# A change to a kernel

A Trainium2 kernel in raw Bass. Each change is traced through the code before it is run; then its result is given, and at the end why.

## The inputs

From the reference program:

~~~python
D_MODEL = 1024
BATCH = 1
SEQ = 1024
DEPTH = 1
DEC_BATCH = 1
DEC_SEQ = 64
PAST_LEN = 2048
CHUNK = 64
D_MIX = D_MODEL
POOL_WIDTH = D_MIX // 2
POOL_WINDOWS = (2, 4, 8, 16)
N_POOL_GROUPS = len(POOL_WINDOWS)
POOL_GROUP_W = POOL_WIDTH // N_POOL_GROUPS
POOL_HIST = max(POOL_WINDOWS) - 1
HEAD_DIM = 64
N_HEADS = (D_MIX - POOL_WIDTH) // HEAD_DIM
N_KV_HEADS = 2
GQ = N_HEADS // N_KV_HEADS
ATTN_WIDTH = N_HEADS * HEAD_DIM
KV_WIDTH = N_KV_HEADS * HEAD_DIM
IN_WIDTH = POOL_WIDTH + ATTN_WIDTH + 2 * KV_WIDTH
WINDOW = 128
PREV_CHUNKS = WINDOW // CHUNK
N_EXPERTS = 64
TOP_K = 6
N_EXPERT_GROUPS = 8
TOPK_GROUPS = 4
D_EXPERT = 256
D_SHARED = 256
ROUTED_SCALE = 2.5
EXPERT_BLOCK = 128
NORM_EPS = 1e-6
kernel_name = 'streaming_pool_swa_sink_moe'
_drawn_inputs = setup_inputs
def setup_inputs(seed: int = 0) -> dict:
    key = jax.random.key(seed)
    ks = jax.random.split(key, 24)
    def nrm(k, shape, scale):
        return jax.random.normal(k, shape, jnp.float32) * scale
    kv_rows = min(WINDOW, PAST_LEN)
    return {
        'x_prompt': nrm(ks[0], (BATCH, SEQ, D_MODEL), 1.0),
        'x_sample': nrm(ks[1], (DEC_BATCH, DEC_SEQ, D_MODEL), 1.0),
        'c_prompt': nrm(ks[2], (BATCH, D_MODEL), 1.0),
        'c_sample': nrm(ks[3], (DEC_BATCH, D_MODEL), 1.0),
        'state_pool': nrm(ks[4], (DEPTH, DEC_BATCH, POOL_HIST, POOL_WIDTH), 1.0),
        'cache_k': nrm(ks[5], (DEPTH, DEC_BATCH, kv_rows, N_KV_HEADS, HEAD_DIM), 1.0),
        'cache_v': nrm(ks[6], (DEPTH, DEC_BATCH, kv_rows, N_KV_HEADS, HEAD_DIM), 1.0),
        'w_ada': nrm(ks[7], (DEPTH, D_MODEL, 6 * D_MODEL), 0.5 * D_MODEL ** -0.5),
        'b_ada': nrm(ks[8], (DEPTH, 6 * D_MODEL), 0.02),
        'norm_gains': 1.0 + nrm(ks[9], (DEPTH, 4, D_MODEL), 0.05),
        'w_in': nrm(ks[10], (DEPTH, D_MODEL, IN_WIDTH), D_MODEL ** -0.5),
        'w_pool': nrm(ks[11], (DEPTH, N_POOL_GROUPS, POOL_GROUP_W, POOL_GROUP_W), POOL_GROUP_W ** -0.5),
        'pool_scale': 1.0 + nrm(ks[12], (DEPTH, POOL_WIDTH), 0.05),
        'attn_sinks': nrm(ks[13], (DEPTH, N_HEADS), 0.5),
        'w_out': nrm(ks[14], (DEPTH, D_MIX, D_MODEL), D_MIX ** -0.5),
        'w_router': nrm(ks[15], (DEPTH, D_MODEL, N_EXPERTS), D_MODEL ** -0.5),
        'router_bias': nrm(ks[16], (DEPTH, N_EXPERTS), 0.01),
        'w_gate': nrm(ks[17], (DEPTH, N_EXPERTS, D_MODEL, D_EXPERT), D_MODEL ** -0.5),
        'w_up': nrm(ks[18], (DEPTH, N_EXPERTS, D_MODEL, D_EXPERT), D_MODEL ** -0.5),
        'w_down': nrm(ks[19], (DEPTH, N_EXPERTS, D_EXPERT, D_MODEL), D_EXPERT ** -0.5),
        'ws_gate': nrm(ks[20], (DEPTH, D_MODEL, D_SHARED), D_MODEL ** -0.5),
        'ws_up': nrm(ks[21], (DEPTH, D_MODEL, D_SHARED), D_MODEL ** -0.5),
        'ws_down': nrm(ks[22], (DEPTH, D_SHARED, D_MODEL), D_SHARED ** -0.5),
    }
def setup_inputs(seed=0):
    import zlib
    import numpy as np
    out = dict(_drawn_inputs(seed))
    spreads = {}
    factors = {'attn_sinks': 8.0}
    for name, (base, spread) in spreads.items():
        noise = np.random.default_rng([zlib.crc32(name.encode()), seed]).standard_normal(out[name].shape)
        drawn = base * np.exp(spread * noise) if base else spread * noise
        out[name] = __import__('jax').numpy.asarray(drawn.astype(out[name].dtype))
    for name, factor in factors.items():
        out[name] = (out[name] * factor).astype(out[name].dtype)
    return out
~~~

## The kernel

This version passes the check below. Parts that the changes do not touch are left out, as marked.

~~~python
from contextlib import ExitStack
import concourse.bass as bass
from concourse import mybir
F32 = mybir.dt.float32
F32R = mybir.dt.float32r
BF16 = mybir.dt.bfloat16
I32 = mybir.dt.int32
U32 = mybir.dt.uint32
ALU = mybir.AluOpType
ACT = mybir.ActivationFunctionType
AX = mybir.AxisListType
P = 128
D = 1024
KD = D // P
SEQ, DEC = 1024, 64
N = SEQ + DEC
NT = -(-N // P)
ROWS = [min(P, N - P * t) for t in range(NT)]
# ... lines 19 to 22 left out
HIST = max(WINDOWS) - 1
HD = 64
# ... lines 25 to 28 left out
NE, TOPK, EG, TOPG = 64, 6, 8, 4
DE = 256
KF = DE // P
SCALE_R = 2.5
# ... lines 33 to 40 stand in the diff
PIECES = 4
WSLOT = KD * 2 * DE + KF * D
# ... lines 43 to 47 left out
for _c in range(2, SEQ // CHUNK):
    CHUNKS.append((64 * _c, 64 * (_c - 2), 192, "odd" if _c % 2 else "v", (_c - 2) // 2))
CHUNKS.append((SEQ, SEQ, 192, "v", SEQ // P))
def build(nc, x_prompt, x_sample, c_prompt, c_sample, state_pool, cache_k, cache_v, w_ada, b_ada,
# ... lines 52 to 54 left out
    with ExitStack() as ctx:
        def sb(name, shape, dt=F32):
            return ctx.enter_context(nc.sbuf_tensor(name, shape, dt))
        def sem(name):
            return ctx.enter_context(nc.semaphore(name))
        h2_rows = nc.dram_tensor("h2_rows", (N, D), F32, kind="Internal").ap()
        x1_rows = nc.dram_tensor("x1_rows", (N, D), F32, kind="Internal").ap()
        y_acc = nc.dram_tensor("y_acc", (N + P, D), F32, kind="Internal").ap()
        BIG, TR, XS, RW = RING * WSLOT, KD * N, NT * D, 4 * 2 * D
        arena = sb("arena", [P, BIG + TR + XS + RW])
        big = arena[:, 0:BIG]
        tr = arena[:, BIG:BIG + TR]
        xs = arena[:, BIG + TR:BIG + TR + XS]
        rowsb = arena[:, BIG + TR + XS:BIG + TR + XS + RW].rearrange("p (a c n) -> p a c n", a=4, c=2)
        def f32r_at(name, where, n):
            return nc.alloc_sbuf_tensor_at(name, [P, n], F32R, offset=SBUF_AT + 4 * where)
        lor = f32r_at("lo_ring", 0, BIG)
        hi_gu = f32r_at("hi_gate_up", BIG + TR, (HIS - 1) * WSLOT + 2 * KD * DE)
        hi_dn = f32r_at("hi_down", BIG + TR + 2 * KD * DE, (HIS - 1) * WSLOT + KF * D)
        MAT = KD * DE
        raw = [nc.alloc_sbuf_tensor_at(f"raw{m}", [P, (RING - 1) * WSLOT + MAT], F32, offset=SBUF_AT + 4 * MAT * m)
               for m in range(3)]
        assert WSLOT == 3 * MAT
        colv = sb("colv", [P, 100])
        sil = sb("sil", [P, KD, 2])
        mods = sb("mods", [P, 2 * KD, 2])
        a1 = sb("a1", [P, KD, 2])
        ident = sb("ident", [P, P])
        ones = sb("ones", [P, P])
        onesb = sb("onesb", [P, P], BF16)
        triub = sb("triub", [P, P], BF16)
        iota1 = sb("iota1", [P, P])
        base = sb("base", [P, TAB])
        padcol = sb("padcol", [P, 1])
        prow = sb("prow", [P, 1])
        iotae = sb("iotae", [P, NE])
        lower8 = sb("lower8", [P, EG, EG])
        rec = sb("rec", [P, 16])
        ss = sb("ss", [P, NT])
        rstd = sb("rstd", [P, NT])
        ss1 = sb("ss1", [P, NT])
        r1 = sb("r1", [P, NT])
        ss2 = sb("ss2", [P, NT])
        r2 = sb("r2", [P, NT])
        ss3 = sb("ss3", [P, NT])
        r3 = sb("r3", [P, NT])
        sink = sb("sink", [P, NJ])
        wrt = sb("wrt", [P, KD, NE])
# ... lines 103 to 111 stand in the diff
        lasti = sb("lasti", [1, NE], I32)
# ... lines 113 to 127 stand in the diff
               (at(0, KD * 512), at(WSLOT + KD * INW, KD * 512), at(WSLOT + KD * INW + KD * 512, KD * 512),
                tr_at(0, KD * 512))]
        q = at(0, NJ * N).rearrange("p (j n) -> p j n", j=NJ)
        kT = at(NJ * N, KL)
# ... lines 132 to 139 left out
        assert sF + 4 * D <= 3 * WSLOT and vat + 10 * KV <= 3 * WSLOT and NJ * N + KL <= WSLOT
        u = at(3 * WSLOT, NG * UL).rearrange("p (g n) -> p g n", g=NG)
        vodd = at(3 * WSLOT + NG * UL, 8 * KV).rearrange("p (t n) -> p t n", n=KV)
        assert NG * UL + 8 * KV <= WSLOT
        wpool = at(vat + 10 * KV, NG * P).rearrange("p (g n) -> p g n", g=NG)
        assert vat + 10 * KV + NG * P <= 3 * WSLOT
        at_g = [2 * WSLOT]
        Xh, Xl = f32r_tiles("Xh", sF + 2 * D, KD), f32r_tiles("Xl", sF + 3 * D, KD)
        aTsh, aTsl = f32r_tiles("aTsh", BIG + TR + WSLOT, KF), f32r_tiles("aTsl", BIG + TR + WSLOT + DE, KF)
        def g_buf(n):
            at_g[0] += n
            assert at_g[0] <= sF + 2 * D
            return at(at_g[0] - n, n)
        shy = [g_buf(D), g_buf(D)]
        sgs, ups, acts = g_buf(DE), g_buf(DE), g_buf(DE)
        actTs = g_buf(KF * P).rearrange("p (k n) -> p k n", k=KF)
# ... lines 156 to 161 left out
        assert WSLOT + 3 * D <= XS
# ... lines 163 to 166 left out
        def s_buf(n):
            at_s[0] += n
            assert at_s[0] <= NT * D
# ... lines 170 to 209 left out
        def pair(b):
            return ps[:, b:b + 2, :].rearrange("p b n -> p (b n)")
# ... lines 212 to 242 left out
        uz_s = sem("uz_s")
# ... lines 244 to 305 left out
        lo_gu = sem("lo_gu")
        lo_d = sem("lo_d")
# ... lines 308 to 314 stand in the diff
        gu_mm = sem("gu_mm")
        silu_s = sem("silu_s")
# ... lines 317 to 320 left out
        slot_col = sem("slot_col")
        dn_mm = sem("dn_mm")
        yw_s = sem("yw_s")
        added = sem("added")
# ... lines 325 to 330 left out
        def chained(eng, s):
            n = [0]
            def link(ins):
                n[0] += 1
                ins.then_inc(s, 1)
                eng.wait_ge(s, n[0])
# ... lines 337 to 361 left out
        def evac_group(eng, n, kind, c, a, n_):
            src = bank(n % 4)
            def copy(out, in_):
                return eng.activation(out, in_, ACT.Copy)
# ... lines 366 to 369 left out
            if kind == "pool":
                out, sc = hT[:, c, a:a + n_], colv[:, 96 + c:97 + c]
                return eng.activation(out, src[:, 0:n_], ACT.Copy, scale=sc)
# ... lines 373 to 380 left out
        def raw_of(e, m):
            return raw[m][:, bass.ds((e & (RING - 1)) * WSLOT, MAT)]
        def lo_of(e, m, n=1):
            return lor[:, bass.ds((e & (RING - 1)) * WSLOT + m * MAT, n * MAT)]
        def hi_of(e, m, n=1):
            if m == 2:
                return hi_dn[:, bass.ds((e & (HIS - 1)) * WSLOT, MAT)]
            return hi_gu[:, bass.ds((e & (HIS - 1)) * WSLOT + m * MAT, n * MAT)]
        def split_rest(eng, e, m):
            return eng.tensor_tensor(lo_of(e, m), raw_of(e, m), hi_of(e, m).bitcast(F32), ALU.subtract)
# ... lines 391 to 394 left out
        def sh_lo(m):
            return lor[:, 3 * WSLOT + m * MAT:3 * WSLOT + (m + 1) * MAT]
# ... lines 397 to 409 stand in the diff
            sp.dma_start(stg[0:48, :], b_ada[0].rearrange("(r n) -> r n", n=P)).then_inc(small_in, 16)
            sp.dma_start(stg[48:80, :], norm_gains[0].rearrange("g (r n) -> (g r) n", n=P)).then_inc(small_in, 16)
# ... lines 412 to 416 left out
            for t in range(6):
                sp.dma_start(xb[t][0:ROWS[t], :], rows_of(x_prompt, x_sample, t)).then_inc(x_in[t], 16)
# ... lines 419 to 422 left out
            for t in range(6, NT):
                sp.wait_ge(ht_mm, t - 5)
                sp.dma_start(xb[t - 6][0:ROWS[t], :], rows_of(x_prompt, x_sample, t)).then_inc(x_in[t], 16)
# ... lines 426 to 448 left out
            def load_gate_up(g, s):
                for m, v in enumerate((gate_v, up_v)):
                    src = v.rearrange("(g s) p n -> s g p n", s=RING)[s, bass.ds(g, 1)].rearrange("a p n -> (a p) n")
                    sp.dma_start(raw_at(m, s), src).then_inc(gu_slot[s], 16)
            def load_down(g, s):
                src = down_v.rearrange("(g s) p k n -> s g p k n", s=RING)[s, bass.ds(g, 1)].rearrange("a p k n -> (a p) k n")
                sp.dma_start(raw_at(2, s).rearrange("p (k n) -> p k n", k=KF), src).then_inc(dn_slot[s], 16)
# ... lines 456 to 460 left out
            for t in range(3):
                sp.dma_start(xf(t)[0:ROWS[t], :], rows_of(x_prompt, x_sample, t)).then_inc(x_in[t], 16)
            sp.dma_start(raw_at(0, 3), ws_gate[0].rearrange("(p k) n -> p (k n)", k=KD)).then_inc(wsh_s, 16)
            sp.dma_start(raw_at(1, 3), ws_up[0].rearrange("(p k) n -> p (k n)", k=KD)).then_inc(wsh_s, 16)
            sp.dma_start(raw_at(2, 3).rearrange("p (k n) -> p k n", k=KF), ws_down[0].rearrange("(k p) n -> p k n", p=P)).then_inc(wsh_s, 16)
            load_expert(0, 0)
            for t in range(NT):
                sp.wait_ge(x1_s, t + 1)
                sp.dma_start(x1_rows[P * t:P * t + ROWS[t], :], xf(t)[0:ROWS[t], :]).then_inc(x1_st[t % 3], 16)
                if 1 <= t < NT - 2:
# ... lines 471 to 473 left out
                    sp.dma_start(xf(u_)[0:ROWS[u_], :], rows_of(x_prompt, x_sample, u_)).then_inc(x_in[u_], 16)
                sp.wait_ge(h2_s, t + 1)
                sp.dma_start(h2_rows[P * t:P * t + ROWS[t], :], h2p[t % 2][0:ROWS[t], :]).then_inc(h2_st[t % 2], 16)
# ... lines 477 to 482 left out
            for t in range(NT):
                sp.wait_ge(shy_s, t + 1)
                sp.dma_start(y_acc[P * t:P * t + ROWS[t], :], shy[t % 2][0:ROWS[t], :]).then_inc(shy_st[t % 2], 16)
# ... lines 486 to 498 left out
            with sp.Fori(1, NE // RING) as g:
                for s in range(RING):
                    last_of = sp.value_load(lasti[0:1, :].rearrange("a (g s) -> a s g", s=RING)[:, s, bass.ds(g - 1, 1)],
                                            min_val=0, max_val=MAX_TILES - 1)
# ... lines 503 to 515 left out
            for t in range(NT):
                if D * t % WSLOT == 0:
                    e = NE - RING + D * t // WSLOT
                    last_of = sp.value_load(lasti[0:1, e:e + 1], min_val=e, max_val=MAX_TILES - 1)
# ... lines 520 to 526 stand in the diff
                sp.wait_ge(fin_s[t % 2], t // 2 + 1)
                sp.dma_start(rows_of(y_prompt, y_sample, t), x1_t(t)[0:ROWS[t], :]).then_inc(stored, 16)
            sp.wait_ge(stored, 16 * (2 + NT))
            sp.wait_ge(pool_st, 32)
        @block.gpsimd
        def _(pool):
# ... lines 533 to 535 left out
            pool.dma_start(rbias[:, :], router_bias[0:1, :].to_broadcast([P, NE])).then_inc(misc_in, 16)
            pool.dma_start(wrt[:, :, :].rearrange("p k n -> p (k n)"), w_router[0].rearrange("(p k) n -> p (k n)", k=KD)).then_inc(misc_in, 16)
            pool.dma_start(stin[:, :], state_pool[0, 0]).then_inc(misc_in, 16)
# ... lines 539 to 545 stand in the diff
            pool.memset(ones[:, :], 1.0)
            pool.memset(onesb[:, :], 1.0)
# ... lines 548 to 552 left out
            pool.iota(base[:, :], [[P, TAB]], base=0, channel_multiplier=0, **low)
            pool.iota(padcol[:, :], [[0, 1]], base=N + 1, channel_multiplier=1, **low)
# ... lines 555 to 560 left out
            pool.memset(wtab[:, :], 0.0).then_inc(const_pool, 1)
            pool.wait_ge(const_pool, 2)
            pool.wait_ge(ada_mm, 4)
            pool.memset(u[:, :, 0:HIST], 0.0).then_inc(uz_s, 1)
# ... lines 565 to 567 left out
            ins.then_inc(uz_s, 1)
            pool.wait_ge(uz_s, 2)
# ... lines 570 to 577 left out
            for t in range(NT):
# ... lines 579 to 581 left out
                pool.tensor_tensor(xf(t)[r, :], xf(t)[r, :], tmpf[r, :], ALU.add).then_inc(x1_s, 1)
# ... lines 583 to 586 left out
                pool.tensor_tensor(h2p[t % 2][r, :].rearrange("p (k q) -> p q k", k=KD),
                                   junkf[r, :].rearrange("p (q k) -> p q k", k=KD),
                                   rowsb[r, 2, c, :].rearrange("p (q k) -> p q k", k=KD), ALU.add).then_inc(h2_s, 1)
# ... lines 590 to 611 left out
                if t + 1 < NT:
                    sh_x(t + 1)
# ... lines 614 to 657 stand in the diff
                pool.tensor_tensor(x1_t(t)[r, :], x1_t(t)[r, :], y_t(t)[r, :], ALU.add).then_inc(fin_s[0], 1)
        @block.scalar
        def _(act):
# ... lines 661 to 665 left out
            for g in range(3):
                three = range(3 * g, 3 * g + 3)
                for t in three:
                    r = slice(0, ROWS[t])
                    act.wait_ge(x_in[t], 16)
                    ins = act.activation(pair(4)[r, :], xb[t % 6][r, :], ACT.Square, accum_out=ss[r, t:t + 1])
# ... lines 672 to 678 left out
                for t in three:
                    r = slice(0, ROWS[t])
                    act.activation(xb[t % 6][r, :], xb[t % 6][r, :], ACT.Copy, scale=rstd[r, t:t + 1]).then_inc(xn_s, 1)
                if g == 0:
                    for b in range(4):
                        act.wait_ge(ada_mm, b + 1)
                        act.activation(mrow[:, 512 * b:512 * (b + 1)], bank(b)[0:2, :], ACT.Copy).then_inc(mrow_s, 1)
            for n, (kind, c, a, n_) in enumerate(groups):
                act.wait_ge(proj_mm, n + 1)
                evac_group(act, n, kind, c, a, n_).then_inc(ev_s, 1)
                if n == N_PROJ - 1:
                    act.wait_ge(outs_mm, 2)
                    act.wait_ge(row_s, 8)
                    act.activation(outst_p[:, 0, :], bank(4)[0:HIST, :], ACT.Copy)
                    act.activation(outst_p[:, 1, :], bank(5)[0:HIST, :], ACT.Copy)
                    act.activation(outst_k[:, 0, :], bank(6)[:, 0:KV], ACT.Copy)
                    act.activation(outst_k[0:DEC, 1, :], bank(6)[0:DEC, KV:2 * KV], ACT.Copy).then_inc(outs_ev, 1)
# ... lines 696 to 700 left out
            def exps(n):
# ... lines 702 to 706 left out
                for j in range(NJ):
                    src = ps[:, 2 * (n % 2) + j // 2, 192 * (j % 2):192 * (j % 2) + nk]
                    ins = act.activation(probs[b][:, j, 0:nk], src, ACT.Exp, bias=small[:, b, 1, j:j + 1],
                                         scale=HD ** -0.5, accum_out=small[:, b, 4, j:j + 1])
                ins.then_inc(ex_s, 1)
            def copy_pta(n):
# ... lines 713 to 716 left out
                if nk >= 128:
                    act.activation(pta[n % 2], bank(4).rearrange("p (j n) -> p j n", j=NJ), ACT.Copy).then_inc(pta_s, 1)
# ... lines 719 to 725 left out
            def h2t_copy(t):
                act.wait_ge(h2t_mm, t + 1)
                act.activation(hT[:, :, P * t:P * t + ROWS[t]],
                               pair(4).rearrange("p (k n) -> p k n", k=KD)[:, :, 0:ROWS[t]], ACT.Copy).then_inc(h2t_s, 1)
            for t in range(NT):
# ... lines 731 to 734 left out
                act.activation(junkf[r, :], pair(2 * (t % 2))[r, :], ACT.Square, accum_out=ss1[r, t:t + 1]).then_inc(ssm_s, 1)
                if t >= 1:
                    h2t_copy(t - 1)
                if 3 <= t < 6:
                    act.wait_ge(wsh_s, 48)
                    act.activation(sh_hi(t - 3), sh_raw(t - 3), ACT.Copy).then_inc(wsh_hi, 1)
# ... lines 741 to 751 left out
            def round_x(t):
# ... lines 753 to 756 left out
                act.activation(Xh[:, :, r], hT[:, :, P * t:P * t + ROWS[t]], ACT.Copy).then_inc(xh_s, 1)
            def sh_silu(t):
# ... lines 759 to 762 left out
                act.activation(sgs[r, :], bank(4)[r, 0:DE], ACT.Silu).then_inc(shs_s, 1)
                act.activation(ups[r, :], bank(4)[r, DE:2 * DE], ACT.Copy).then_inc(shs_s, 1)
            def sh_tail(t):
# ... lines 766 to 769 left out
                act.activation(shy[t % 2][r, :], pair(0)[r, :], ACT.Copy).then_inc(shy_s, 1)
            def at_copy(t):
                r = slice(0, ROWS[t])
                act.wait_ge(sht_mm, t + 1)
                src = bank(5)[:, 0:DE].rearrange("p (k n) -> p k n", k=KF)[:, :, r]
                act.activation(actTs[:, :, r], src, ACT.Copy)
                act.activation(aTsh[:, :, r], src, ACT.Copy).then_inc(ath_s, 1)
# ... lines 777 to 791 left out
            def round_gate_up(e):
                act.wait_ge(gu_ready, e + 1)
                for m in range(2):
                    act.activation(hi_of(e, m), raw_of(e, m), ACT.Copy).then_inc(round_gu, 1)
            def round_down(e):
                act.wait_ge(dn_ready, e + 1)
                act.activation(hi_of(e, 2), raw_of(e, 2), ACT.Copy).then_inc(round_d, 1)
            def xt_copy(i):
                act.wait_ge(xt_mm, i + 1)
                act.activation(xTh, pair(0).rearrange("p (k n) -> p k n", k=KD), ACT.Copy).then_inc(xt_s, 1)
            def silu_of(i):
                act.wait_ge(gu_mm, i + 1)
                act.activation(sg, bank(4)[:, 0:DE], ACT.Silu).then_inc(silu_s, 1)
# ... lines 805 to 814 stand in the diff
            xt_copy(0)
            round_gate_up(1)
            round_down(0)
# ... lines 818 to 824 stand in the diff
                with act.If(f > 1):
                    round_gate_up(e + 1)
                act.wait_ge(gu_mm, i + 1)
                act.wait_ge(act_s, i)
                act.activation(sg, bank(4)[:, 0:DE], ACT.Silu).then_inc(silu_s, 1)
# ... lines 830 to 839 stand in the diff
                    act.wait_ge(y_in[t], 32)
                    ins = act.activation(pair(4)[r, :], y_t(t)[r, :], ACT.Square, accum_out=ss3[r, t:t + 1])
# ... lines 842 to 848 left out
        def _(dve):
# ... lines 850 to 858 left out
            def mean_eps(s):
                return dve.tensor_scalar(s, s, 1.0 / D, EPS, ALU.mult, ALU.add)
# ... lines 861 to 868 left out
            link(dve.tensor_tensor(mods[:, :, :], bank(6)[:, 0:4 * KD].rearrange("p (r c) -> p r c", c=2),
                                   colv[:, 0:2 * KD].unsqueeze(2).to_broadcast([P, 2 * KD, 2]), ALU.add))
            dve.scalar_tensor_tensor(a1[:, :, :], mods[:, KD:2 * KD, :], 1.0,
                                     colv[:, 48:48 + KD].unsqueeze(2).to_broadcast([P, KD, 2]), ALU.add, ALU.mult)\
# ... lines 873 to 875 left out
            for t in range(NT):
# ... lines 877 to 880 left out
                src = pair(2 * (t % 2))
                for k in range(KD):
                    ins = dve.tensor_scalar(hT[:, k, P * t:P * t + ROWS[t]], src[:, P * k:P * k + ROWS[t]],
                                            a1[:, k, c:c + 1], mods[:, k, c:c + 1], ALU.mult, ALU.add)
# ... lines 885 to 888 left out
            def pooling():
                dve.wait_ge(ev_s, N_U)
                dve.wait_ge(outs_mm, 1)
                dve.wait_ge(uz_s, 1)
                for g, w in enumerate(WINDOWS):
# ... lines 894 to 898 left out
                    first = slice(HIST, HIST + w - 1)
# ... lines 900 to 903 left out
                    dve.tensor_copy(u[:, g, first], fix[:, 0:w - 1]).then_inc(pooled, 1)
                    dve.wait_ge(pooled, g + 1)
            for i, (_, kind, gain_row) in enumerate(VECS):
                for k in range(KD):
                    m = KD * i + k
                    dve.wait_ge(piece_in[m % PIECES], 16 * (m // PIECES + 1))
                    for c in range(2):
                        if k == 0:
                            dve.tensor_scalar(acc[c], piece[m % PIECES], sil[:, k, c:c + 1], None, ALU.mult).then_inc(acc_s, 1)
                        else:
                            dve.wait_ge(acc_s, 2 * m + c - 1)
                            dve.scalar_tensor_tensor(acc[c], piece[m % PIECES], sil[:, k, c:c + 1], acc[c],
                                                     ALU.mult, ALU.add).then_inc(acc_s, 1)
                dve.wait_ge(bg_in, 16 * sum(1 + (g is not None) for _, _, g in VECS[:i + 1]))
                dve.wait_ge(row_mm, i + 1)
                for c in range(2):
                    row = rowsb[:, kind, c, :]
                    link(dve.tensor_tensor(row, pair(6 if c == 0 else 4), brow, ALU.add))
                    if kind == 1:
                        dve.scalar_tensor_tensor(row, row, 1.0, grow, ALU.add, ALU.mult).then_inc(row_s, 1)
# ... lines 924 to 928 left out
            def maxima(n):
# ... lines 930 to 938 left out
                dve.tensor_tensor(v[:, 2, :], sink[:, :], v[:, 1, :], ALU.add).then_inc(mx_s, 1)
# ... lines 940 to 1029 left out
            link(dve.tensor_reduce(den[:, :], wn, AX.X, ALU.add))
# ... lines 1031 to 1039 left out
            link(dve.tensor_scalar(wp[:, :, :, 1], mask, 0.0, prow[:, 0:1], ALU.mult, ALU.add))
# ... lines 1041 to 1043 left out
            for j in range(1, NT):
                link(dve.scalar_tensor_tensor(ntl[:, :], cnt[:, :], float(P * j), ntl[:, :], ALU.is_gt, ALU.add))
            link(dve.tensor_tensor_scan(tend[:, :], ones[:, 0:NE], ntl[:, :], 0.0, ALU.mult, ALU.add))
            link(dve.tensor_tensor(tst[:, :], tend[:, :], ntl[:, :], ALU.subtract))
            link(dve.tensor_scalar(tst[:, :], tst[:, :], float(P), 1.0, ALU.mult, ALU.add))
            start9 = tst[:, :].unsqueeze(1).to_broadcast([P, NT, NE])
            dve.tensor_tensor(sel[:, 0:8, :], bank(6).rearrange("p (t e) -> p t e", e=NE), start9[:, 0:8, :], ALU.add)
            link(dve.tensor_tensor(sel[:, 8:9, :], bank(7)[:, 0:NE].unsqueeze(1), start9[:, 8:9, :], ALU.add))
            link(dve.tensor_tensor(pos.rearrange("p e t -> p t e"), sel, mask, ALU.mult))
            dve.tensor_scalar(lasti[:, :], tend[0:1, :], -1.0, None, ALU.add)
            link(dve.tensor_scalar(cnt, tend[:, :], float(P), None, ALU.mult))
            ef = score[0:1, 0:4, :].rearrange("p t e -> p (t e)")[:, 0:TAB]
            step = NT * NE * TOPK // NE
            for a in range(0, TAB, step):
                m = min(step, TAB - a)
# ... lines 1059 to 1061 left out
                link(dve.tensor_reduce(ef[:, a:a + m], past, AX.X, ALU.add))
            link(dve.tensor_scalar(ef, ef, float(NE - 1), None, ALU.min))
            first = rtmp[0:1, 0:TAB]
            link(dve.memset(first[:, 0:1], 1.0))
            link(dve.tensor_tensor(first[:, 1:TAB], ef[:, 1:TAB], ef[:, 0:TAB - 1], ALU.is_gt))
            link(dve.tensor_scalar(rtmp[0:1, TAB:2 * TAB], ef, float(NE - 1), 1.0, ALU.is_lt, ALU.add))
            dve.tensor_tensor(ftab[:, :], first, rtmp[0:1, TAB:2 * TAB], ALU.mult)
# ... lines 1069 to 1071 left out
            def one_hot(i):
                e = dve.value_load(etab[0:1, bass.ds(i, 1)], min_val=0, max_val=NE - 1)
# ... lines 1074 to 1081 stand in the diff
                dve.wait_ge(dstep, 2 * i + 1)
# ... lines 1083 to 1089 stand in the diff
            def gate_up_rest(e):
                for m in range(2):
                    dve.wait_ge(round_gu, 2 * e + m + 1)
                    split_rest(dve, e, m).then_inc(lo_gu, 1)
            def xt_rest(i):
                dve.wait_ge(xt_s, i + 1)
                dve.tensor_tensor(xTl, pair(0).rearrange("p (k n) -> p k n", k=KD), xTh.bitcast(F32), ALU.subtract)\
                    .then_inc(xtl_s, 1)
            def at_rest(i):
# ... lines 1099 to 1124 stand in the diff
                with dve.If(f > 1):
# ... lines 1126 to 1140 stand in the diff
                mean_eps(ss3[:, three]).then_inc(fin_ms, 1)
                dve.wait_ge(fin_sq, g + 1)
                link(dve.reciprocal(r3[:, three], r3[:, three]))
                for t in range(3 * g, 3 * g + 3):
# ... lines 1145 to 1147 left out
                    if t % 2:
                        dve.wait_ge(fin_g, t + 1)
                        dve.tensor_tensor(x1_t(t)[r, :], x1_t(t)[r, :], y_t(t)[r, :], ALU.add).then_inc(fin_s[t % 2], 1)
        @block.tensor
        def _(pe):
            pe.wait_ge(const_pool, 1)
            pe.wait_ge(small_in, 16 * 5)
            pe.transpose(bank(7)[:, 0:100], stg[:, :], ident[0:100, 0:100]).then_inc(stg_t, 1)
            def transposes(t):
# ... lines 1157 to 1160 left out
                for k in range(KD):
                    ins = pe.transpose(pair(2 * (t % 2))[:, P * k:P * k + ROWS[t]], xb[t % 6][r, P * k:P * (k + 1)],
                                       ident[r, r])
# ... lines 1164 to 1171 left out
            for r_ in range(2 * KD):
                ins = pe.transpose(bank(6)[:, 2 * r_:2 * r_ + 2], mrow[:, P * r_:P * (r_ + 1)], ident[0:2, 0:2])
# ... lines 1174 to 1178 left out
            for g in range(NG):
                pe.transpose(bank(4)[:, HIST * g:HIST * (g + 1)], stin[:, P * g:P * (g + 1)], ident[0:HIST, 0:HIST])
            pe.transpose(bank(5)[:, 0:WIN], ckin[:, :], ident[:, :]).then_inc(misc_mm, 1)
# ... lines 1182 to 1192 left out
            for n, (kind, c, a, n_) in enumerate(groups):
# ... lines 1194 to 1226 left out
                if n == N_PROJ - 1:
                    pe.wait_ge(ev_s, N_PROJ)
                    pe.transpose(bank(6)[:, 0:KV], kT[:, SEQ - WIN:SEQ], ident[:, :])
                    pe.transpose(bank(6)[0:DEC, KV:2 * KV], kT[:, SEQ + WIN:KL], ident[:, :]).then_inc(outs_mm, 1)
# ... lines 1231 to 1308 left out
            def passes(out, at_h, at_l, w_h, w_l, k, first, last):
                pe.matmul(out, at_h[:, k, :], w_h, start=first, stop=False)
                pe.matmul(out, at_h[:, k, :], w_l, start=False, stop=False)
                return pe.matmul(out, at_l[:, k, :], w_h, start=False, stop=last)
# ... lines 1313 to 1317 left out
            def swiglu_out(b, ah, al, wh, wl):
                for half in range(2):
                    c = slice(512 * half, 512 * half + 512)
                    dh, dl = [w.rearrange("p (k n) -> p k n", k=KF) for w in (wh, wl)]
                    for k in range(KF):
                        ins = passes(bank(b + half), ah, al, dh[:, k, c], dl[:, k, c], k, k == 0, k == KF - 1)
# ... lines 1324 to 1331 left out
            def sh_t(t):
# ... lines 1333 to 1336 left out
                for k in range(KF):
                    ins = pe.transpose(bank(5)[:, P * k:P * k + ROWS[t]], acts[r, P * k:P * (k + 1)], ident[r, r])
                ins.then_inc(sht_mm, 1)
            for t in range(NT):
# ... lines 1341 to 1346 left out
                if t == 6:
# ... lines 1348 to 1351 left out
                            ins = pe.matmul(out, (triub if s == tt else onesb)[:, :], maskb[:, s, :],
                                            start=(s == 0), stop=(s == min(tt, NT - 1)))
# ... lines 1354 to 1370 stand in the diff
            def expert_in(i):
                e = expert(i)
                pe.wait_ge(lo_gu, 2 * e + 2)
                pe.wait_ge(xtl_s, i + 1)
                swiglu_in(xTh, xTl, hi_of(e, 0, 2), lo_of(e, 0, 2)).then_inc(gu_mm, 1)
            def act_t(i):
                pe.wait_ge(act_s, i + 1)
                for k in range(KF):
                    ins = pe.transpose(bank(5)[:, P * k:P * (k + 1)], act_m[:, P * k:P * (k + 1)], ident[:, :])
# ... lines 1380 to 1410 stand in the diff
        "w_gate", "w_up", "w_down", "ws_gate", "ws_up", "ws_down"]
_OUTS = [(1, SEQ, D), (1, DEC, D), (1, 1, HIST, PW), (1, 1, WIN, 2, HD), (1, 1, WIN, 2, HD),
         (1, 1, HIST, PW), (1, 1, WIN, 2, HD), (1, 1, WIN, 2, HD)]
def kernel(**inputs):
# ... lines 1415 to 1420 left out
    for name in _INS:
        a = _np.asarray(inputs[name])
        if name == "w_in":
            qcols = a[..., PW:PW + 512].reshape(1, D, 2, NJ, HD).transpose(0, 1, 3, 2, 4).reshape(1, D, 512)
            a = _np.concatenate([a[..., :PW], qcols, a[..., PW + 512:]], axis=-1)
# ... lines 1426 to 1433 left out
~~~

## The check

Each version is built for the chip and then run in the instruction-level simulator with its race detector on. The run must end, and the outputs must be finite and agree with the reference within bounds. A version can fail by a data race, a semaphore race, a deadlock, NaN or inf, wrong values, a read of memory that it has not written, or a refusal by the build. The simulator fills memory that was never written with NaN and refuses most reads of bytes that still belong to an earlier tile. The race detector takes semaphore waits and drains, with what follows from them, as order. Queue order serves between TensorE's matmuls and transposes, except in the row-tile case below; on another engine it does not order a compute instruction's write after an earlier compute instruction's read, whatever the distance. It also counts as data races, when nothing orders them, two engines on one PSUM bank and 32-partition quadrant, reads included; two matmuls from different row tiles of one tiling mode into one bank and quadrant; and two Pool instructions in which different Q7 cores both read or both write the same 16 partitions, the cores being counted from each operand's start partition. A wait on an engine's compute instruction covers its earlier compute instructions. Most reads of SBUF or PSUM bytes last written under another tensor's name are refused, padding included.

## Change 1, to the kernel above

~~~diff
--- before.py
+++ after.py
@@ -33,8 +33,9 @@
 EPS = 1e-6
 MAX_TILES = -(-(N * TOPK + NE * P) // P)
 GROUPS, GROUP = 7, 8
-assert NE + GROUPS * GROUP >= MAX_TILES
-TAB = NE + GROUPS * GROUP + 3
+AHEAD = 3
+assert NE - 1 + GROUPS * GROUP >= MAX_TILES and GROUP % 2 == 0 and NE % 2 == 0
+TAB = NE + GROUPS * GROUP + AHEAD
 RING = 4
 HIS = 2
 SBUF_AT = 16512
@@ -103,9 +104,9 @@
         rbias = sb("rbias", [P, NE])
         wtab = sb("wtab", [P, TAB])
         itab = sb("itab", [P, TAB])
-        idxg = sb("idxg", [P, 1], I32)
-        idxs = sb("idxs", [P, 1], I32)
-        wcol = sb("wcol", [P, 1])
+        idxg = [sb(f"idxg{b}", [P, 1], I32) for b in range(2)]
+        idxs = [sb(f"idxs{b}", [P, 1], I32) for b in range(2)]
+        wcol = [sb(f"wcol{b}", [P, 1]) for b in range(2)]
         sl = sb("sl", [P, 4])
         etab = sb("etab", [1, TAB], I32)
         ftab = sb("ftab", [1, TAB], I32)
@@ -113,15 +114,15 @@
         hT = tr[:, :].rearrange("p (k n) -> p k n", k=KD)
         def tr_at(at, n):
             return tr[:, at:at + n]
-        xg = tr_at(0, D)
-        yw = tr_at(D, D)
-        oh = tr_at(2 * D, NT * P // 2).bitcast(BF16).rearrange("p (t s) -> p t s", t=NT)
-        sg = tr_at(3 * D, DE)
-        act_m = tr_at(3 * D + DE, DE)
+        xg = [tr_at(0, D), tr_at(D, D)]
+        yw = [tr_at(2 * D, D), tr_at(3 * D, D)]
+        oh = tr_at(4 * D, NT * P // 2).bitcast(BF16).rearrange("p (t s) -> p t s", t=NT)
+        sg = tr_at(5 * D, DE)
+        act_m = tr_at(5 * D + DE, DE)
         def f32r_tiles(name, where, k):
             return f32r_at(name, where, k * P)[:, :].rearrange("p (k n) -> p k n", k=k)
-        xTh, xTl = f32r_tiles("xTh", BIG + 4 * D, KD), f32r_tiles("xTl", BIG + 5 * D, KD)
-        aTh, aTl = f32r_tiles("aTh", BIG + 6 * D, KF), f32r_tiles("aTl", BIG + 6 * D + DE, KF)
+        xTh, xTl = f32r_tiles("xTh", BIG + 6 * D, KD), f32r_tiles("xTl", BIG + 7 * D, KD)
+        aTh, aTl = f32r_tiles("aTh", BIG + 8 * D, KF), f32r_tiles("aTl", BIG + 5 * D + 2 * DE, KF)
         def at(a, n):
             return big[:, a:a + n]
         ada = [a_.rearrange("p (k n) -> p k n", k=KD) for a_ in
@@ -308,7 +309,7 @@
         oh_s = sem("oh_s")
         slot_mm = sem("slot_mm")
         idx_s = sem("idx_s")
-        gathered = sem("gathered")
+        gathered = [sem("gathered_even"), sem("gathered_odd")]
         xt_mm = sem("xt_mm")
         xt_s = sem("xt_s")
         xtl_s = sem("xtl_s")
@@ -397,13 +398,20 @@
         def sh_hi(m):
             return hi_dn[:, 0:MAT] if m == 2 else hi_gu[:, m * MAT:(m + 1) * MAT]
         def tiles(eng, tile, last):
-            with eng.Fori(1, NE) as i:
-                tile(i)
+            with eng.Fori(0, NE // 2 - 1) as p:
+                tile(p * 2 + 1, 1)
+                tile(p * 2 + 2, 0)
             with eng.Fori(0, GROUPS) as g:
-                with eng.If(g * GROUP + NE <= last):
-                    with eng.Fori(0, GROUP) as j:
-                        with eng.If(g * GROUP + NE + j <= last):
-                            tile(g * GROUP + NE + j)
+                with eng.If(g * GROUP + (NE - 1) <= last):
+                    with eng.Fori(0, GROUP // 2) as p:
+                        for odd in (1, 0):
+                            i = g * GROUP + p * 2 + (NE - odd)
+                            with eng.If(i <= last):
+                                tile(i, odd)
+        def last_tile(eng, last, step):
+            for odd in range(2):
+                with eng.If((last & 1) == odd):
+                    step(last, odd)
         block = ctx.enter_context(nc.Block())
         @block.sync
         def _(sp):
@@ -520,7 +528,7 @@
                     sp.wait_ge(dn_mm, last_of + 1)
                 sp.dma_start(x1_t(t)[0:ROWS[t], :], x1_rows[P * t:P * t + ROWS[t], :]).then_inc(y_in[t], 16)
             last = sp.value_load(lasti[0:1, NE - 1:NE], min_val=NE - 1, max_val=MAX_TILES - 1)
-            sp.wait_ge(added, 16 * (last + 2))
+            sp.wait_ge(added, 16 * (last + 3))
             for t in range(NT):
                 sp.dma_start(y_t(t)[0:ROWS[t], :], y_acc[P * t:P * t + ROWS[t], :]).then_inc(y_in[t], 16)
             for t in range(NT):
@@ -539,7 +547,8 @@
             pool.dma_start(ckin[:, :], cache_k[0, 0].rearrange("s h d -> s (h d)")).then_inc(misc_in, 16)
             pool.dma_start(k_s[0, 0, 0:DEC], cache_k[0, 0, DEC:WIN]).then_inc(pool_st, 16)
             pool.dma_start(v_s[0, 0, 0:DEC], cache_v[0, 0, DEC:WIN]).then_inc(pool_st, 16)
-            pool.dma_start(y_acc[N:N + P, :], x_prompt[0, 0:P, :]).then_inc(added, 16)
+            for r in (0, P // 2):
+                pool.dma_start(y_acc[N + r:N + r + P // 2, :], x_prompt[0, r:r + P // 2, :]).then_inc(added, 16)
             link(pool.memset(ident[:, :], 0.0))
             pool.affine_select(out=ident[:, :], in_=ident[:, :], compare_op=ALU.not_equal, fill=1.0, base=0,
                                pattern=[[-1, P]], channel_multiplier=1).then_inc(const_pool, 1)
@@ -614,44 +623,48 @@
             sh_act(NT - 1)
             for b in range(2):
                 pool.wait_ge(shy_st[b], 16 * ((NT + 1 - b) // 2))
-            pool.wait_ge(added, 16)
+            pool.wait_ge(added, 32)
             gather_bound, add_bound = pool.to_reg(N - 1), pool.to_reg(N + P - 1)
-            def gather(i):
+            def gather(i, b):
                 pool.wait_ge(idx_s, i + 1)
                 pool.sem_inc(pool_turn, 1)
-                pool.indirect_dma_start(out=xg, out_offset=None, in_=h2_rows,
-                                        in_offset=bass.IndirectOffsetOnAxis(ap=idxg[:, 0:1], axis=0),
-                                        bounds_check=gather_bound, oob_is_err=False).then_inc(gathered, 16)
-            def scatter_add(i):
+                pool.indirect_dma_start(out=xg[b], out_offset=None, in_=h2_rows,
+                                        in_offset=bass.IndirectOffsetOnAxis(ap=idxg[b][:, 0:1], axis=0),
+                                        bounds_check=gather_bound, oob_is_err=False).then_inc(gathered[b], 16)
+            def scatter_add(i, b):
+                pool.wait_ge(added, 16 * (i + 2))
                 pool.wait_ge(yw_s, i + 2)
                 pool.sem_inc(pool_turn, 1)
-                pool.indirect_dma_start(out=y_acc, out_offset=bass.IndirectOffsetOnAxis(ap=idxs[:, 0:1], axis=0),
-                                        in_=yw, in_offset=None, bounds_check=add_bound,
+                pool.indirect_dma_start(out=y_acc, out_offset=bass.IndirectOffsetOnAxis(ap=idxs[b][:, 0:1], axis=0),
+                                        in_=yw[b], in_offset=None, bounds_check=add_bound,
                                         compute_op=ALU.add).then_inc(added, 16)
             def down_rest(e):
                 pool.wait_ge(round_d, e + 1)
                 split_rest(pool, e, 2).then_inc(lo_d, 1)
             pool.wait_ge(shd_mm, NT)
-            pool.memset(xg, 0.0).then_inc(uz_s, 1)
+            for b in range(2):
+                ins = pool.memset(xg[b], 0.0)
+            ins.then_inc(uz_s, 1)
             pool.wait_ge(uz_s, 3)
-            gather(0)
+            gather(0, 0)
+            gather(1, 1)
             pool.wait_ge(xt_mm, 1)
-            gather(1)
+            gather(2, 0)
+            down_rest(0)
+            pool.wait_ge(xt_mm, 2)
+            gather(3, 1)
             pool.wait_ge(tables, 1)
             last = pool.value_load(lasti[0:1, NE - 1:NE], min_val=NE - 1, max_val=MAX_TILES - 1)
-            down_rest(0)
-            pool.wait_ge(xt_mm, 2)
-            gather(2)
-            def tile(i):
+            def tile(i, odd):
                 f = pool.value_load(ftab[0:1, bass.ds(i, 1)], min_val=0, max_val=2)
                 e = pool.value_load(etab[0:1, bass.ds(i, 1)], min_val=0, max_val=NE - 1)
-                pool.wait_ge(xt_mm, i + 2)
-                gather(i + 2)
                 with pool.If(f > 0):
                     down_rest(e)
-                scatter_add(i - 1)
+                pool.wait_ge(xt_mm, i + 2)
+                gather(i + AHEAD, 1 - odd)
+                scatter_add(i - 1, 1 - odd)
             tiles(pool, tile, last)
-            scatter_add(last)
+            last_tile(pool, last, scatter_add)
             for t in range(0, NT, 2):
                 r = slice(0, ROWS[t])
                 pool.wait_ge(fin_g, t + 1)
@@ -805,10 +818,10 @@
             def at_copy(i):
                 act.wait_ge(at_mm, i + 1)
                 act.activation(aTh, bank(5)[:, 0:DE].rearrange("p (k n) -> p k n", k=KF), ACT.Copy).then_inc(at_s, 1)
-            def y_of(i):
+            def y_of(i, b):
                 act.wait_ge(slot_col, i + 1)
                 act.wait_ge(dn_mm, i + 1)
-                act.activation(yw, pair(2), ACT.Copy, scale=wcol[:, 0:1]).then_inc(yw_s, 1)
+                act.activation(yw[b], pair(2), ACT.Copy, scale=wcol[b][:, 0:1]).then_inc(yw_s, 1)
             act.wait_ge(tables, 1)
             act.wait_ge(shd_mm, NT)
             round_gate_up(0)
@@ -818,7 +831,7 @@
             silu_of(0)
             xt_copy(1)
             last = act.value_load(lasti[0:1, NE - 1:NE], min_val=NE - 1, max_val=MAX_TILES - 1)
-            def tile(i):
+            def tile(i, odd):
                 f = act.value_load(ftab[0:1, bass.ds(i, 1)], min_val=0, max_val=2)
                 e = act.value_load(etab[0:1, bass.ds(i, 1)], min_val=0, max_val=NE - 1)
                 at_copy(i - 1)
@@ -830,10 +843,10 @@
                 xt_copy(i + 1)
                 with act.If(f > 0):
                     round_down(e)
-                y_of(i - 1)
+                y_of(i - 1, 1 - odd)
             tiles(act, tile, last)
             at_copy(last)
-            y_of(last)
+            last_tile(act, last, y_of)
             for g in range(3):
                 for t in range(3 * g, 3 * g + 3):
                     r = slice(0, ROWS[t])
@@ -1074,8 +1087,10 @@
                 dve.scalar_tensor_tensor(oh, pos[:, bass.ds(e, 1), :].rearrange("p a t -> p t a").to_broadcast([P, NT, P]),
                                          base[:, bass.ds(i, 1)], iota1[:, :].unsqueeze(1).to_broadcast([P, NT, P]),
                                          ALU.subtract, ALU.is_equal).then_inc(oh_s, 1)
-            def slots(i):
+            def slots(i, b, first=False):
                 s = bank(6)
+                if not first:
+                    dve.wait_ge(gathered[b], 8 * (i - b))
                 dve.wait_ge(slot_mm, i + 1)
                 dve.tensor_reduce(sl[:, 0:1], s[:, 0:2], AX.X, ALU.add)
                 dve.tensor_reduce(wtab[:, bass.ds(i, 1)], s[:, 2:5], AX.X, ALU.add).then_inc(dstep, 1)
@@ -1083,7 +1098,7 @@
                 dve.tensor_scalar(sl[:, 1:2], sl[:, 0:1], 0.0, padcol[:, 0:1], ALU.is_equal, ALU.mult).then_inc(dstep, 1)
                 dve.wait_ge(dstep, 2 * i + 2)
                 dve.scalar_tensor_tensor(itab[:, bass.ds(i, 1)], sl[:, 0:1], -1.0, sl[:, 1:2], ALU.add, ALU.add)
-                dve.scalar_tensor_tensor(idxg[:, 0:1], sl[:, 0:1], -1.0, sl[:, 1:2], ALU.add, ALU.add).then_inc(idx_s, 1)
+                dve.scalar_tensor_tensor(idxg[b][:, 0:1], sl[:, 0:1], -1.0, sl[:, 1:2], ALU.add, ALU.add).then_inc(idx_s, 1)
             def act_of(i):
                 dve.wait_ge(silu_s, i + 1)
                 dve.tensor_tensor(act_m, sg, bank(4)[:, DE:2 * DE], ALU.mult).then_inc(act_s, 1)
@@ -1099,26 +1114,26 @@
                 dve.wait_ge(at_s, i + 1)
                 dve.tensor_tensor(aTl, bank(5)[:, 0:DE].rearrange("p (k n) -> p k n", k=KF), aTh.bitcast(F32), ALU.subtract)\
                     .then_inc(atl_s, 1)
-            def slot_columns(i):
-                dve.tensor_copy(wcol[:, 0:1], wtab[:, bass.ds(i, 1)])
-                dve.tensor_copy(idxs[:, 0:1], itab[:, bass.ds(i, 1)]).then_inc(slot_col, 1)
+            def slot_columns(i, b):
+                dve.tensor_copy(wcol[b][:, 0:1], wtab[:, bass.ds(i, 1)])
+                dve.tensor_copy(idxs[b][:, 0:1], itab[:, bass.ds(i, 1)]).then_inc(slot_col, 1)
             dve.sem_inc(yw_s, 1)
             one_hot(0)
-            slots(0)
+            slots(0, 0, first=True)
             gate_up_rest(0)
+            one_hot(1)
+            slots(1, 1, first=True)
             xt_rest(0)
-            one_hot(1)
-            dve.wait_ge(gathered, 16)
-            slots(1)
+            one_hot(2)
+            slots(2, 0)
             gate_up_rest(1)
-            one_hot(2)
             act_of(0)
             xt_rest(1)
-            dve.wait_ge(gathered, 32)
-            slots(2)
             one_hot(3)
+            slots(3, 1)
+            one_hot(4)
             last = dve.value_load(lasti[0:1, NE - 1:NE], min_val=NE - 1, max_val=MAX_TILES - 1)
-            def tile(i):
+            def tile(i, odd):
                 f = dve.value_load(ftab[0:1, bass.ds(i, 1)], min_val=0, max_val=2)
                 e = dve.value_load(etab[0:1, bass.ds(i, 1)], min_val=0, max_val=NE - 1)
                 at_rest(i - 1)
@@ -1126,15 +1141,14 @@
                     gate_up_rest(e + 1)
                 act_of(i)
                 xt_rest(i + 1)
-                dve.wait_ge(gathered, 16 * (i + 2))
-                slots(i + 2)
+                slots(i + AHEAD, 1 - odd)
                 dve.wait_ge(added, 16 * i)
-                slot_columns(i - 1)
-                one_hot(i + 3)
+                slot_columns(i - 1, 1 - odd)
+                one_hot(i + AHEAD + 1)
             tiles(dve, tile, last)
             at_rest(last)
             dve.wait_ge(added, 16 * (last + 1))
-            slot_columns(last)
+            last_tile(dve, last, slot_columns)
             for g in range(3):
                 three = slice(3 * g, 3 * g + 3)
                 dve.wait_ge(fin_ss, g + 1)
@@ -1354,17 +1368,19 @@
                     ins.then_inc(rank_mm, 1)
             sh_t(NT - 1)
             sh_out(NT - 1)
-            def slots(i):
+            def slots(i, first=False):
                 e = pe.value_load(etab[0:1, bass.ds(i, 1)], min_val=0, max_val=NE - 1)
+                if not first:
+                    pe.wait_ge(idx_s, i)
                 pe.wait_ge(oh_s, i + 1)
                 for t in range(NT):
                     ins = pe.matmul(bank(6)[:, 0:5], oh[:, t, :], wp[:, t, bass.ds(e, 1), :].rearrange("p a c -> p (a c)"),
                                     start=(t == 0), stop=(t == NT - 1))
                 ins.then_inc(slot_mm, 1)
-            def x_t(i):
-                pe.wait_ge(gathered, 16 * (i + 1))
+            def x_t(i, b):
+                pe.wait_ge(gathered[b], 8 * (i - b) + 16)
                 for k in range(KD):
-                    ins = pe.transpose(pair(0)[:, P * k:P * (k + 1)], xg[:, P * k:P * (k + 1)], ident[:, :])
+                    ins = pe.transpose(pair(0)[:, P * k:P * (k + 1)], xg[b][:, P * k:P * (k + 1)], ident[:, :])
                 ins.then_inc(xt_mm, 1)
             def expert(i):
                 return pe.value_load(etab[0:1, bass.ds(i, 1)], min_val=0, max_val=NE - 1)
@@ -1380,31 +1396,28 @@
                 ins.then_inc(at_mm, 1)
             def expert_out(i):
                 e = expert(i)
+                pe.wait_ge(yw_s, i + 1)
                 pe.wait_ge(lo_d, e + 1)
                 pe.wait_ge(atl_s, i + 1)
                 swiglu_out(2, aTh, aTl, hi_of(e, 2), lo_of(e, 2)).then_inc(dn_mm, 1)
             pe.wait_ge(tables, 1)
             pe.wait_ge(shy_s, NT)
-            slots(0)
-            x_t(0)
-            pe.wait_ge(idx_s, 1)
+            slots(0, first=True)
             slots(1)
+            x_t(0, 0)
+            slots(2)
             expert_in(0)
-            x_t(1)
-            pe.wait_ge(idx_s, 2)
-            slots(2)
+            x_t(1, 1)
+            slots(3)
             last = pe.value_load(lasti[0:1, NE - 1:NE], min_val=NE - 1, max_val=MAX_TILES - 1)
-            def tile(i):
+            def tile(i, odd):
                 act_t(i - 1)
                 expert_in(i)
-                x_t(i + 1)
-                pe.wait_ge(idx_s, i + 2)
-                slots(i + 2)
-                pe.wait_ge(yw_s, i)
+                x_t(i + 1, 1 - odd)
+                slots(i + AHEAD)
                 expert_out(i - 1)
             tiles(pe, tile, last)
             act_t(last)
-            pe.wait_ge(yw_s, last + 1)
             expert_out(last)
 _INS = ["x_prompt", "x_sample", "c_prompt", "c_sample", "state_pool", "cache_k", "cache_v", "w_ada", "b_ada",
         "norm_gains", "w_in", "w_pool", "pool_scale", "attn_sinks", "w_out", "w_router", "router_bias",
~~~

### Trace

1. The hunks in order.
- Constants: AHEAD = 3. TAB is unchanged at 64+56+3 = 123.
- `idxg`, `idxs` and `wcol` become pairs.
- `xg` and `yw` become pairs in `tr`. `oh`, `sg`, `act_m`, `xTh`, `xTl`, `aTh` and `aTl` move.
- `gathered` becomes two semaphores by parity.
- `tiles` is unrolled by two, and `last_tile` is new.
- SP's final `added` count rises by 16.
- The initial fill of y_acc's pad rows becomes two DMAs.
- Pool: gathers run three tiles ahead, scatters wait on `added`, and `down_rest` moves before the gather.
- ACT: `y_of` takes a buffer.
- DVE: `slots` and `slot_columns` take buffers, and the prologue is reordered.
- PE: the `idx_s` wait moves into `slots`, the `yw_s` wait into `expert_out`, and the prologue is reordered.

2. Does the loop visit every tile once? MAX_TILES = ceil((6528+8192)/128) = 115. `Fori` excludes its end, as the old `Fori(1, NE)` followed by NE shows. Now p = 0..30 gives tiles 1..62. The groups give 8g+2p+63 (odd=1) and 8g+2p+64 (odd=0), so 63..118. Parities match the flags. The outer test starts at 63, and `last` is at least 63. The largest static index is 118+4 = 122, inside TAB = 123.

3. Do the new places in `tr` overlap? TR = 8*1088 = 8704 words.
- xg 0..2048, yw 2048..4096, oh 4096..4672.
- sg 5120..5376, act_m 5376..5632, aTl 5632..5888.
- xTh 6144..7168, xTl 7168..8192, aTh 8192..8448.

All are disjoint and inside. Each f32r tensor is written under its own name by ACT or DVE before PE reads it, and `xg` is zeroed and gathered under the arena's name.

4. Could an older occupant of `tr` still be live? hT fills all of it until the shared expert ends. Pool waits `shd_mm, NT` before the memset, and ACT waits for it too. DVE's first `oh` write comes after lines that are left out. The old oh at 2048..2624 already covered token columns of the last tile (k=1), so the order it needed also serves 4096..4672. `pos` and `wp` are made while hT is live, so they cannot sit there.

5. SBUF bytes: the arena is 50688*4 = 202752 from 16512, ending at 219264. The printed small tensors, each rounded up to 32 bytes, come to about 9250 with the new three, ending near 228510 against 229376. Growth is at most 96 bytes. Any further allocation in left-out lines is unseen, but the printed sum fits.

6. Gather counts. Before gather i of parity b there were (i-b)/2 gathers, worth 8*(i-b). `slots` waits that before rewriting idxg[b]: i=2 gives 16, i=3 gives 16, i=66 gives 528 (33 gathers). `x_t` adds 16. Can two gathers of one parity be in flight? gather(i+3) follows `xt_mm, i + 2`, hence x_t(i+1), which itself waited for gather(i+1). Only one is in flight per semaphore, which meets the Trainium skill's DMA advice of one semaphore per in-flight slot. The same wait protects xg[b].

7. Buffer arguments: for odd i, i+3, i+1 and i-1 are even, and `1 - odd` = 0. For even i they are 1. All four engines agree.

8. `added` counts. The fill gives 32. `scatter_add(i)` waits 16*(i+2), meaning scatters 0..i-1 are finished, so accumulates never overlap. `slot_columns(i-1)` waits 16*i = 32+16*(i-2), so scatter i-3 is done and idxs[b] is free. y_of(i-3) preceded that scatter through `yw_s`, so wcol[b] is free; y_of(i-1) follows `slot_col`, so yw[b] is free. SP waits 16*(last+3) = 32+16*(last+1). The tail wait 16*(last+1) covers scatter last-2.

9. Could DVE's wait for 16 in tile 1 be met by either of the two fills? It might look like a semaphore race. DVE has already passed `slots(2, 0)`, which waits on gather 0, issued after `pool.wait_ge(added, 32)`. Both fills are ordered before it. For i=3 the value 48 can come only from scatter 0.

10. Prologue run.
- DVE one_hot(0), slots(0): idx_s 1. Pool gather(0).
- DVE gate_up_rest(0) needs only ACT. Then one_hot(1); PE slots(1) has idx_s 1 and oh_s 2; DVE slots(1) gives idx_s 2, and gather(1) goes.
- PE x_t(0), ACT xt_copy(0), DVE xt_rest(0), one_hot(2).
- PE slots(2) has idx_s 2 and oh_s 3; DVE slots(2) has gather 0; gather(2) goes.
- PE expert_in(0) has lo_gu 2 and xtl_s 1. x_t(1) follows, so pair(0) is free.
- ACT silu_of(0), xt_copy(1). DVE act_of(0), xt_rest(1), one_hot(3).
- PE slots(3) then has oh_s 4; idx_s reaches 4; Pool gather(3) goes.

No cycle.

11. Middle tile i=10. PE: act_t(9), expert_in(10), x_t(11), slots(13) with idx_s 13 and oh_s 14, expert_out(9). oh_s 14 comes from one_hot(13) in DVE's tile 9. DVE slots(13) needs gather 11, issued in Pool's tile 8, then `added` 160, which is scatter 7, also issued in Pool's tile 8. ACT y_of(9) needs slot_col 10, given by DVE here. Pool gather(13) needs idx_s 14, which PE and DVE supply before expert_out(9); scatter 9 comes later. Does the moved `down_rest` block? It needs round_d from ACT's tile 10, after xt_copy(11), whose gather 11 is issued already. No cycle closes.

12. Bank 6 and `sl`: PE slots(i) waits `idx_s, i`, so DVE's reads of bank 6 have ended. DVE's next `slots` waits for that matmul through `slot_mm`, so its rewrite of `sl` follows the earlier reads by a semaphore. `oh` is rewritten only after `slots` waited for the same `slot_mm`. The reads of wtab and itab come tiles later, past such waits.

13. Pair(2): expert_out(i-1) waits yw_s i, the old value; expert_out(last) waits last+1. y_of(i-2) has read by then. Pair(0), bank 4 and bank 5 keep their chains through xtl_s, act_s and atl_s.

14. Weight slots: round_down(e) overwrites the hi slot of e-2 after y_of(i-2) waited dn_mm i-1 in the tile before. `down_rest` moves only within Pool's tile, behind the same `round_d` wait.

15. Tiles past `last`: one_hot matches nothing, so idxg = N + partition, above the bound N-1, and xg keeps finite rows because both halves were zeroed. Gathers last+2 and last+3 are still issued, but with every index above the bound they write no row of xg. y_t needs 9216 words and cannot lie in `tr`; its exact place is left out.

16. `last_tile` uses `(last & 1) == odd`. `&` on a loaded value appears in `e & (RING - 1)`; an equality condition has no printed precedent, so a small doubt about the builder remains. Waiters on `pool_turn`, if any, are left out.

17. Weighing: no race, cycle or wrong count is found in the printed lines. The riskiest new access is the write of idxs[b], wcol[b] and yw[b] while an earlier scatter may still read; `dve.wait_ge(added, 16 * i)`, with the fill now worth 32 and scatters serialised by `pool.wait_ge(added, 16 * (i + 2))`, closes it. The forecast is a pass, with the residual risk in unseen lines and the equality condition.

Verdict before the run: it passes the check (chance of passing: 82 in 100).

### Result

The version passed the check.

## Why change 1 passed

A near version failed with a semaphore race:

~~~text
SemaphoreRace: PE (I-5874) waits for semaphore $225 gathered >= 16, which can be met by Pool (I-760) (incremented it to 16) and also by Pool (I-763) (incremented it to 32): on hardware the wait may pass after either.
~~~

From that version to this one:

~~~diff
--- before.py
+++ after.py
@@ -310,5 +310,5 @@
         slot_mm = sem("slot_mm")
         idx_s = sem("idx_s")
-        gathered = sem("gathered")
+        gathered = [sem("gathered_even"), sem("gathered_odd")]
         xt_mm = sem("xt_mm")
         xt_s = sem("xt_s")
@@ -631,6 +631,7 @@
                 pool.indirect_dma_start(out=xg[b], out_offset=None, in_=h2_rows,
                                         in_offset=bass.IndirectOffsetOnAxis(ap=idxg[b][:, 0:1], axis=0),
-                                        bounds_check=gather_bound, oob_is_err=False).then_inc(gathered, 16)
+                                        bounds_check=gather_bound, oob_is_err=False).then_inc(gathered[b], 16)
             def scatter_add(i, b):
+                pool.wait_ge(added, 16 * (i + 2))
                 pool.wait_ge(yw_s, i + 2)
                 pool.sem_inc(pool_turn, 1)
@@ -1087,6 +1088,8 @@
                                          base[:, bass.ds(i, 1)], iota1[:, :].unsqueeze(1).to_broadcast([P, NT, P]),
                                          ALU.subtract, ALU.is_equal).then_inc(oh_s, 1)
-            def slots(i, b):
+            def slots(i, b, first=False):
                 s = bank(6)
+                if not first:
+                    dve.wait_ge(gathered[b], 8 * (i - b))
                 dve.wait_ge(slot_mm, i + 1)
                 dve.tensor_reduce(sl[:, 0:1], s[:, 0:2], AX.X, ALU.add)
@@ -1117,11 +1120,10 @@
             dve.sem_inc(yw_s, 1)
             one_hot(0)
-            slots(0, 0)
+            slots(0, 0, first=True)
             gate_up_rest(0)
             one_hot(1)
-            slots(1, 1)
+            slots(1, 1, first=True)
             xt_rest(0)
             one_hot(2)
-            dve.wait_ge(gathered, 16)
             slots(2, 0)
             gate_up_rest(1)
@@ -1129,5 +1131,4 @@
             xt_rest(1)
             one_hot(3)
-            dve.wait_ge(gathered, 32)
             slots(3, 1)
             one_hot(4)
@@ -1141,5 +1142,4 @@
                 act_of(i)
                 xt_rest(i + 1)
-                dve.wait_ge(gathered, 16 * (i + 2))
                 slots(i + AHEAD, 1 - odd)
                 dve.wait_ge(added, 16 * i)
@@ -1379,5 +1379,5 @@
                 ins.then_inc(slot_mm, 1)
             def x_t(i, b):
-                pe.wait_ge(gathered, 16 * (i + 1))
+                pe.wait_ge(gathered[b], 8 * (i - b) + 16)
                 for k in range(KD):
                     ins = pe.transpose(pair(0)[:, P * k:P * (k + 1)], xg[b][:, P * k:P * (k + 1)], ident[:, :])
~~~

It could most easily have broken at `gather(0, 0)` and `gather(1, 1)`. No `xt_mm` wait separates them, so both DMAs can be in flight when PE starts `x_t(0, 0)`. What keeps them apart is `.then_inc(gathered[b], 16)`, with PE waiting `gathered[b], 8 * (i - b) + 16`. Tile 0 waits for 16 on the even semaphore, which by then only gather 0 can raise. The next even increment, gather 2, is issued after `pool.wait_ge(xt_mm, 1)`, which x_t(0) gives after passing its wait.

The near version counted both gathers on one `gathered`. Its message says PE's wait for >= 16 can be met by Pool I-760 or I-763; these are likely gathers 0 and 1. The rule is in the message and in the Trainium skill's DMA page: engines of two DMAs finish independently, so a shared count can fill before the first transfer has landed. PE could then transpose stale rows of `xg[0]`.

DVE's plain waits for 16 and 32 on the same semaphore became `dve.wait_ge(gathered[b], 8 * (i - b))` inside `slots`. The line `pool.wait_ge(added, 16 * (i + 2))` likewise keeps one scatter in flight on `added`; leaving out that line alone was not run.

On a chip. No chip run of this version is shown, and a pass in the simulator leaves that open.

The trace in hindsight. The forecast was right. Step 6 decided it: gathers i+1 and i+3 share a parity, and `xt_mm, i + 2` puts x_t(i+1) between them, so each semaphore has one gather in flight. Step 8 does the same for scatters.

A false phrase stands in step 14: "`down_rest` moves only within Pool's tile". In the prologue `down_rest(0)` also moved, ahead of Pool's `tables` wait. This is harmless: it loads no table value, and ACT posts `round_d` only after its own `tables` wait.

Step 17 ranked the `idxs` reuse as riskiest; the near run failed at the gathers. It also lists `wcol[b]` with what a scatter may still read, which is false: the scatter reads `idxs[b]` and `yw[b]`, and `wcol[b]` is read by ACT's `y_of`, as step 8 has it.

The pass settles step 16's doubt about the equality condition and step 5's space total. Steps 4, 15 and 16 leaned partly on left-out lines.

To carry over. When double-buffering lets two DMAs be in flight together, check that each wait's count can come only from the DMA it means: one semaphore per slot, with the slot's next DMA issued after that wait has passed or after the increments that it counts.
